# Re-interleaving the start of the MLP: operand sums for the fast matrix product, RMS statistics and first hidden block spread over the Pool, PE, ACT and DVE engines

A Trainium2 kernel in raw Bass, reviewed for correctness before it was run.

## The reference

~~~python
import math
import jax, jax.numpy as jnp
from jax import lax
import numpy as np
D_MODEL = 1024
BATCH = 1
SEQ = 1024
DEPTH = 2
N_MEM = 256
EPS = 1e-6
MLA_HEADS = 8
MLA_NOPE = 64
MLA_ROPE = 32
MLA_V = 64
MLA_Q_RANK = 256
MLA_KV_RANK = 128
ROPE_THETA = 10000.0
Q_BLOCK = 128
SSM_HEADS = 4
SSM_HEADDIM = 64
SSM_INNER = SSM_HEADS * SSM_HEADDIM
SSM_GROUPS = 2
SSM_STATE = 64
SSM_CONV = 4
SSM_CHUNK = 128
SSM_XBC = SSM_INNER + 2 * SSM_GROUPS * SSM_STATE
LRU_WIDTH = 256
LRU_BLOCKS = 4
LRU_BLOCK = LRU_WIDTH // LRU_BLOCKS
LRU_CONV = 4
LRU_C = 8.0
MEM_HEADS = 4
MEM_HEAD_DIM = D_MODEL // MEM_HEADS
D_FF = 4 * D_MODEL
MLA_OUT = MLA_HEADS * MLA_V
MIX_WIDTH = MLA_OUT + SSM_INNER + LRU_WIDTH
IN_SPLITS = (
    MLA_Q_RANK,
    MLA_KV_RANK,
    MLA_ROPE,
    SSM_INNER,
    SSM_INNER,
    SSM_GROUPS * SSM_STATE,
    SSM_GROUPS * SSM_STATE,
    SSM_HEADS,
    LRU_WIDTH,
    LRU_WIDTH,
)
D_IN_PROJ = sum(IN_SPLITS)
kernel_name = "hymba_mla_ssd_rglru_trunk"
def rms_norm(x, g):
    xf = x.astype(jnp.float32)
    y = xf * lax.rsqrt(jnp.mean(xf * xf, axis=-1, keepdims=True) + EPS)
    return (y * g.astype(jnp.float32)).astype(x.dtype)
def split_cols(u, sizes):
    offsets = []
    acc = 0
    for s in sizes[:-1]:
        acc += s
        offsets.append(acc)
    return jnp.split(u, offsets, axis=-1)
def causal_depthwise_conv(x, w, b):
    k_width = w.shape[0]
    s = x.shape[1]
    xp = jnp.pad(x, ((0, 0), (k_width - 1, 0), (0, 0)))
    y = b
    for k in range(k_width):
        y = y + xp[:, k:k + s, :] * w[k]
    return y
def rope_tables(positions):
    half = MLA_ROPE // 2
    inv_freq = ROPE_THETA ** (-jnp.arange(half, dtype=jnp.float32) * 2.0 / MLA_ROPE)
    ang = positions.astype(jnp.float32)[..., None] * inv_freq
    return jnp.cos(ang)[:, :, None, :], jnp.sin(ang)[:, :, None, :]
def apply_rope(x, cos, sin):
    xf = x.astype(jnp.float32)
    half = MLA_ROPE // 2
    x1, x2 = xf[..., :half], xf[..., half:]
    out = jnp.concatenate([x1 * cos - x2 * sin, x2 * cos + x1 * sin], axis=-1)
    return out.astype(x.dtype)
def causal_block_attention(q, k, v, scale):
    b, s, h, dk = q.shape
    dv = v.shape[-1]
    nb = s // Q_BLOCK
    qb = q.reshape(b, nb, Q_BLOCK, h, dk).transpose(1, 0, 2, 3, 4)
    kpos = jnp.arange(s)
    def one_block(args):
        qi, i = args
        sc = jnp.einsum('bqhd,bkhd->bhqk', qi, k).astype(jnp.float32) * scale
        qpos = i * Q_BLOCK + jnp.arange(Q_BLOCK)
        mask = kpos[None, :] <= qpos[:, None]
        sc = jnp.where(mask[None, None], sc, -jnp.inf)
        p = jax.nn.softmax(sc, axis=-1).astype(v.dtype)
        return jnp.einsum('bhqk,bkhd->bqhd', p, v)
    out = lax.map(one_block, (qb, jnp.arange(nb)))
    return out.transpose(1, 0, 2, 3, 4).reshape(b, s, h * dv)
def mla_group(c_q, c_kv, k_rope_raw, cos, sin, q_norm_g, kv_norm_g, w_uq, w_ukv):
    b, s, _ = c_q.shape
    q = (rms_norm(c_q, q_norm_g) @ w_uq).reshape(b, s, MLA_HEADS, MLA_NOPE + MLA_ROPE)
    q_nope, q_rope = q[..., :MLA_NOPE], q[..., MLA_NOPE:]
    q = jnp.concatenate([q_nope, apply_rope(q_rope, cos, sin)], axis=-1)
    kv = (rms_norm(c_kv, kv_norm_g) @ w_ukv).reshape(b, s, MLA_HEADS, MLA_NOPE + MLA_V)
    k_nope, v = kv[..., :MLA_NOPE], kv[..., MLA_NOPE:]
    k_rope = apply_rope(k_rope_raw[:, :, None, :], cos, sin)
    k = jnp.concatenate([k_nope, jnp.broadcast_to(k_rope, (b, s, MLA_HEADS, MLA_ROPE))], axis=-1)
    scale = 1.0 / math.sqrt(MLA_NOPE + MLA_ROPE)
    return causal_block_attention(q, k, v, scale)
def segsum(a):
    t = a.shape[-1]
    a_rep = jnp.broadcast_to(a[..., :, None], a.shape + (t,))
    strict = jnp.tril(jnp.ones((t, t), dtype=bool), -1)
    cs = jnp.cumsum(jnp.where(strict, a_rep, 0.0), axis=-2)
    incl = jnp.tril(jnp.ones((t, t), dtype=bool), 0)
    return jnp.where(incl, cs, -jnp.inf)
def ssd_chunked(x, dt, a_neg, bm, cm):
    b, s, h, p = x.shape
    n = bm.shape[-1]
    nc = s // SSM_CHUNK
    xdt = (x.astype(jnp.float32) * dt[..., None]).reshape(b, nc, SSM_CHUNK, h, p)
    bc = bm.astype(jnp.float32).reshape(b, nc, SSM_CHUNK, h, n)
    cc = cm.astype(jnp.float32).reshape(b, nc, SSM_CHUNK, h, n)
    a = (dt * a_neg).reshape(b, nc, SSM_CHUNK, h).transpose(0, 3, 1, 2)
    a_cum = jnp.cumsum(a, axis=-1)
    lmat = jnp.exp(segsum(a))
    scores = jnp.einsum('bclhn,bcshn->bhcls', cc, bc) * lmat
    y_diag = jnp.einsum('bhcls,bcshp->bclhp', scores, xdt)
    decay_states = jnp.exp(a_cum[..., -1:] - a_cum)
    states = jnp.einsum('bclhn,bhcl,bclhp->bchpn', bc, decay_states, xdt)
    chunk_tot = jnp.pad(a_cum[..., -1], ((0, 0), (0, 0), (1, 0)))
    decay_chunk = jnp.exp(segsum(chunk_tot))
    states = jnp.concatenate([jnp.zeros_like(states[:, :1]), states], axis=1)
    states = jnp.einsum('bhzc,bchpn->bzhpn', decay_chunk, states)[:, :-1]
    y_off = jnp.einsum('bclhn,bchpn,bhcl->bclhp', cc, states, jnp.exp(a_cum))
    return (y_diag + y_off).reshape(b, s, h, p)
def mamba2_group(z, xs, bs, cs, dt_raw, conv_w, conv_b, dt_bias, a_log, d_skip, norm_g):
    b, s, _ = xs.shape
    xbc = jax.nn.silu(causal_depthwise_conv(jnp.concatenate([xs, bs, cs], axis=-1), conv_w, conv_b))
    xs, bs, cs = split_cols(xbc, (SSM_INNER, SSM_GROUPS * SSM_STATE, SSM_GROUPS * SSM_STATE))
    dt = jax.nn.softplus(dt_raw.astype(jnp.float32) + dt_bias.astype(jnp.float32))
    a_neg = -jnp.exp(a_log.astype(jnp.float32))
    xh = xs.reshape(b, s, SSM_HEADS, SSM_HEADDIM)
    rep = SSM_HEADS // SSM_GROUPS
    bm = jnp.repeat(bs.reshape(b, s, SSM_GROUPS, SSM_STATE), rep, axis=2)
    cm = jnp.repeat(cs.reshape(b, s, SSM_GROUPS, SSM_STATE), rep, axis=2)
    y = ssd_chunked(xh, dt, a_neg, bm, cm) + d_skip.astype(jnp.float32)[:, None] * xh.astype(jnp.float32)
    y = y.reshape(b, s, SSM_INNER) * jax.nn.silu(z.astype(jnp.float32))
    yg = y.reshape(b, s, SSM_GROUPS, SSM_INNER // SSM_GROUPS)
    yg = yg * lax.rsqrt(jnp.mean(yg * yg, axis=-1, keepdims=True) + EPS)
    return (yg.reshape(b, s, SSM_INNER) * norm_g.astype(jnp.float32)).astype(xs.dtype)
def lru_combine(c1, c2):
    a1, b1 = c1
    a2, b2 = c2
    return a1 * a2, a2 * b1 + b2
def rglru_group(xr, gate, conv_w, conv_b, w_a, b_a, w_i, b_i, lam):
    b, s, _ = xr.shape
    xr = causal_depthwise_conv(xr, conv_w, conv_b)
    xb = xr.reshape(b, s, LRU_BLOCKS, LRU_BLOCK)
    r = jax.nn.sigmoid(jnp.einsum('bsnd,nde->bsne', xb, w_a) + b_a).reshape(b, s, LRU_WIDTH)
    i = jax.nn.sigmoid(jnp.einsum('bsnd,nde->bsne', xb, w_i) + b_i).reshape(b, s, LRU_WIDTH)
    log_a = -LRU_C * r.astype(jnp.float32) * jax.nn.softplus(-lam.astype(jnp.float32))
    a = jnp.exp(log_a)
    u = jnp.sqrt(-jnp.expm1(2.0 * log_a)) * (i * xr).astype(jnp.float32)
    _, h = lax.associative_scan(lru_combine, (a, u), axis=1)
    return (h * jax.nn.gelu(gate.astype(jnp.float32), approximate=True)).astype(xr.dtype)
def memory_cross_attention(h, m, w_mq, w_mk, w_mv, w_mo):
    b, s, _ = h.shape
    q = (h @ w_mq).reshape(b, s, MEM_HEADS, MEM_HEAD_DIM)
    k = (m @ w_mk).reshape(b, N_MEM, MEM_HEADS, MEM_HEAD_DIM)
    v = (m @ w_mv).reshape(b, N_MEM, MEM_HEADS, MEM_HEAD_DIM)
    sc = jnp.einsum('bshd,bmhd->bhsm', q, k).astype(jnp.float32) / math.sqrt(MEM_HEAD_DIM)
    p = jax.nn.softmax(sc, axis=-1).astype(v.dtype)
    o = jnp.einsum('bhsm,bmhd->bshd', p, v).reshape(b, s, D_MODEL)
    return o @ w_mo
def setup_inputs(seed: int = 0) -> dict:
    key = jax.random.key(seed)
    ks = iter(jax.random.split(key, 64))
    L = DEPTH
    def nrm(shape, scale):
        return jax.random.normal(next(ks), shape, jnp.float32) * scale
    def gain(shape):
        return 1.0 + nrm(shape, 0.02)
    x = nrm((BATCH, SEQ, D_MODEL), 1.0)
    mem = nrm((BATCH, N_MEM, D_MODEL), 1.0)
    offset = jax.random.randint(next(ks), (BATCH, 1), 0, 1024, dtype=jnp.int32)
    positions = offset + jnp.arange(SEQ, dtype=jnp.int32)[None, :]
    dt0 = jnp.exp(jax.random.uniform(next(ks), (L, SSM_HEADS), jnp.float32, math.log(1e-3), math.log(1e-1)))
    ssm_dt_bias = dt0 + jnp.log(-jnp.expm1(-dt0))
    ssm_a_log = jnp.log(jax.random.uniform(next(ks), (L, SSM_HEADS), jnp.float32, 1.0, 16.0))
    a_c = jax.random.uniform(next(ks), (L, LRU_WIDTH), jnp.float32, 0.9, 0.999)
    sig = a_c ** (1.0 / LRU_C)
    lru_lambda = jnp.log(sig) - jnp.log1p(-sig)
    return {
        "x": x,
        "mem": mem,
        "positions": positions,
        "mix_norm_g": gain((L, D_MODEL)),
        "w_in": nrm((L, D_MODEL, D_IN_PROJ), D_MODEL ** -0.5),
        "mla_q_norm_g": gain((L, MLA_Q_RANK)),
        "mla_kv_norm_g": gain((L, MLA_KV_RANK)),
        "mla_w_uq": nrm((L, MLA_Q_RANK, MLA_HEADS * (MLA_NOPE + MLA_ROPE)), MLA_Q_RANK ** -0.5),
        "mla_w_ukv": nrm((L, MLA_KV_RANK, MLA_HEADS * (MLA_NOPE + MLA_V)), MLA_KV_RANK ** -0.5),
        "mla_out_g": gain((L, MLA_OUT)),
        "ssm_conv_w": nrm((L, SSM_CONV, SSM_XBC), SSM_CONV ** -0.5),
        "ssm_conv_b": nrm((L, SSM_XBC), 0.01),
        "ssm_dt_bias": ssm_dt_bias,
        "ssm_a_log": ssm_a_log,
        "ssm_d": gain((L, SSM_HEADS)),
        "ssm_norm_g": gain((L, SSM_INNER)),
        "lru_conv_w": nrm((L, LRU_CONV, LRU_WIDTH), LRU_CONV ** -0.5),
        "lru_conv_b": nrm((L, LRU_WIDTH), 0.01),
        "lru_w_a": nrm((L, LRU_BLOCKS, LRU_BLOCK, LRU_BLOCK), LRU_BLOCK ** -0.5),
        "lru_b_a": nrm((L, LRU_BLOCKS, LRU_BLOCK), 0.01),
        "lru_w_i": nrm((L, LRU_BLOCKS, LRU_BLOCK, LRU_BLOCK), LRU_BLOCK ** -0.5),
        "lru_b_i": nrm((L, LRU_BLOCKS, LRU_BLOCK), 0.01),
        "lru_lambda": lru_lambda,
        "lru_out_g": gain((L, LRU_WIDTH)),
        "w_out": nrm((L, MIX_WIDTH, D_MODEL), MIX_WIDTH ** -0.5),
        "xattn_norm_g": gain((L, D_MODEL)),
        "mem_norm_g": gain((L, D_MODEL)),
        "w_mq": nrm((L, D_MODEL, D_MODEL), D_MODEL ** -0.5),
        "w_mk": nrm((L, D_MODEL, D_MODEL), D_MODEL ** -0.5),
        "w_mv": nrm((L, D_MODEL, D_MODEL), D_MODEL ** -0.5),
        "w_mo": nrm((L, D_MODEL, D_MODEL), D_MODEL ** -0.5),
        "mlp_norm_g": gain((L, D_MODEL)),
        "w_mlp1": nrm((L, D_MODEL, D_FF), D_MODEL ** -0.5),
        "w_mlp2": nrm((L, D_FF, D_MODEL), D_FF ** -0.5),
        "final_norm_g": gain((D_MODEL,)),
    }
def reference(x, mem, positions, mix_norm_g, w_in, mla_q_norm_g, mla_kv_norm_g, mla_w_uq, mla_w_ukv,
              mla_out_g, ssm_conv_w, ssm_conv_b, ssm_dt_bias, ssm_a_log, ssm_d, ssm_norm_g,
              lru_conv_w, lru_conv_b, lru_w_a, lru_b_a, lru_w_i, lru_b_i, lru_lambda, lru_out_g,
              w_out, xattn_norm_g, mem_norm_g, w_mq, w_mk, w_mv, w_mo, mlp_norm_g, w_mlp1, w_mlp2,
              final_norm_g):
    cos, sin = rope_tables(positions)
    for l in range(DEPTH):
        h = rms_norm(x, mix_norm_g[l])
        u = h @ w_in[l]
        c_q, c_kv, k_rope, z, xs, bs, cs, dt_raw, xr, gate = split_cols(u, IN_SPLITS)
        y_mla = mla_group(c_q, c_kv, k_rope, cos, sin, mla_q_norm_g[l], mla_kv_norm_g[l],
                          mla_w_uq[l], mla_w_ukv[l])
        y_ssm = mamba2_group(z, xs, bs, cs, dt_raw, ssm_conv_w[l], ssm_conv_b[l], ssm_dt_bias[l],
                             ssm_a_log[l], ssm_d[l], ssm_norm_g[l])
        y_lru = rglru_group(xr, gate, lru_conv_w[l], lru_conv_b[l], lru_w_a[l], lru_b_a[l],
                            lru_w_i[l], lru_b_i[l], lru_lambda[l])
        y_mix = jnp.concatenate([rms_norm(y_mla, mla_out_g[l]), y_ssm, rms_norm(y_lru, lru_out_g[l])], axis=-1)
        x = x + y_mix @ w_out[l]
        x = x + memory_cross_attention(rms_norm(x, xattn_norm_g[l]), rms_norm(mem, mem_norm_g[l]),
                                       w_mq[l], w_mk[l], w_mv[l], w_mo[l])
        hm = rms_norm(x, mlp_norm_g[l]) @ w_mlp1[l]
        x = x + jnp.square(jax.nn.relu(hm)) @ w_mlp2[l]
    return rms_norm(x, final_norm_g)
_drawn_inputs = setup_inputs
def setup_inputs(seed=0):
    import zlib
    import numpy as np
    out = dict(_drawn_inputs(seed))
    spreads = {}
    factors = {'mla_q_norm_g': 5.213,
     'mla_out_g': 4.166,
     'ssm_conv_b': 8.0,
     'ssm_d': 8.0,
     'ssm_norm_g': 6.07,
     'lru_b_a': 8.0,
     'lru_b_i': 8.0,
     'lru_out_g': 6.107,
     'xattn_norm_g': 8.0,
     'mem_norm_g': 8.0,
     'mlp_norm_g': 2.918,
     'final_norm_g': 2.863}
    for name, (base, spread) in spreads.items():
        noise = np.random.default_rng([zlib.crc32(name.encode()), seed]).standard_normal(out[name].shape)
        drawn = base * np.exp(spread * noise) if base else spread * noise
        out[name] = __import__('jax').numpy.asarray(drawn.astype(out[name].dtype))
    for name, factor in factors.items():
        out[name] = (out[name] * factor).astype(out[name].dtype)
    return out
~~~

## The kernel before

This version passed the check below.

Parts that the change does not touch are left out, as marked.

~~~python
from contextlib import ExitStack
import numpy as np
import concourse.bass as bass
from concourse import mybir
F32 = mybir.dt.float32
F32R = mybir.dt.float32r
I32 = mybir.dt.int32
BF16 = mybir.dt.bfloat16
ALU = mybir.AluOpType
ACT = mybir.ActivationFunctionType
AX = mybir.AxisListType
P = 128
DEPTH = 2
T = 1024
HT = 512
NBLK = T // P
D = 1024
DC = D // P
NMEM = 256
EPS = 1e-6
HEADS, NOPE, ROPE, DV = 8, 64, 32, 64
DQ = NOPE + ROPE
QR, KVR = 256, 128
SH, SP_, SN, SG = 4, 64, 64, 2
SI = SH * SP_
LW = 256
XH, XD = 4, 256
FF = 4096
FFB = 512
NFB = FF // FFB
NFP = 2 * NFB
TILE = 1024
W2_BLK = (0, 2, 3, 1)
NEG = -3.0e38
C_CQ, C_CKV, C_KR, C_Z, C_XS, C_BS, C_CS, C_DT, C_XR, C_GT = (
    int(v) for v in np.cumsum([0, QR, KVR, ROPE, SI, SI, SG * SN, SG * SN, SH, LW]))
T_CQ, T_CKV, T_MISC, T_XR, T_GT, T_Z, T_XS, T_B, T_C = 0, 2, 3, 4, 6, 8, 10, 12, 13
N_IN = 14
R_IN = 0
R_OUT = N_IN // 2
R_X = R_OUT + DC // 2
R_MO = R_X + 3 * DC // 2
R_MLP = R_MO + DC // 2
U_IN, U_OUT = R_IN, R_OUT
U_MO = U_OUT + DC // 2
U_MLP = U_MO + DC // 2
_SMALL = [("mix_g", DC), ("xattn_g", DC), ("mlp_g", DC), ("mem_g", DC), ("q_g", 2), ("kv_g", 1),
# ... lines 48 to 50 left out
SM = {}
# ... lines 52 to 55 left out
NSM = _n
WH = 2 * P + NOPE
PAIRS = HEADS // 2
UNITS = PAIRS * 2 * NBLK
# ... lines 60 to 77 left out
SIDE = side_tasks()
SIDE_NO = {(kind, i): n for n, (_, kind, i) in enumerate(SIDE)}
BY_ACT, BY_DVE = ("Q", "K", "EL", "EA", "RB"), ("Q", "CB", "TR", "Y")
# ... lines 81 to 86 left out
X_ORDER = "qqkvqkvkqvkvqkvkqvkvqkvq"
X_TILES = [(kind, X_ORDER[:n].count(kind)) for n, kind in enumerate(X_ORDER)]
X_NO = {tile: n for n, tile in enumerate(X_TILES)}
X_PAIRS = {"q": (0, 3, 8, 11), "k": (1, 4, 6, 9), "v": (2, 5, 7, 10)}
# ... lines 91 to 93 left out
TWO_PI = (6.28125, 0.0019350051879882812, 3.019916e-07)
# ... lines 95 to 104 left out
def trunk(nc, xT, memT, posb, ropec, small, final_g, wt, wv, wh, lruw, outT):
    ctx = ExitStack()
    base = 16512
    K = 1024
    def at(name, offset, shape, dt=F32):
        return nc.alloc_sbuf_tensor_at(name, shape, dt, offset=base + offset, align_bytes=4)
    def sem(name):
        return ctx.enter_context(nc.semaphore(name))
    with ctx:
        A, B, RAW = 32 * K, 96 * K, 160 * K
        SPL = RAW + 8 * K
        G1 = SPL + 16 * K
        G2 = G1 + 12 * K
        CST = G2 + 8256
# ... lines 119 to 158 left out
        EL = at("EL", G1 + 2 * K, [P, SH, P])
        EA = at("EA", G1 + 4 * K, [P, SH, P])
# ... lines 161 to 198 left out
        ps = ctx.enter_context(nc.psum_tensor("ps", [P, 8, HT], F32))
        def banks(b, n=2):
            return ps[:, b:b + n, :].rearrange("p b t -> p (b t)")
        rope_d = nc.dram_tensor("rope_tables", [P, T], F32, kind="Internal").ap()
        memn_d = nc.dram_tensor("memory_normed", [P, DC, NMEM], F32, kind="Internal").ap()
# ... lines 204 to 333 left out
        SCALE = 1.0 / float(np.sqrt(DQ))
        XSCALE = 1.0 / float(np.sqrt(XD))
        N_MIX, N_CQ, N_CKV, N_LRU, N_XA, N_MLP = range(6)
# ... lines 337 to 347 left out
        with nc.Fori(0, DEPTH) as layer:
            with nc.Block() as block:
                @block.sync
                def _(sp):
# ... lines 352 to 373 left out
                    for c in range(1, PAIRS):
                        if c == 1:
                            for s in range(2):
                                sp.wait_ge(t_ready[s], R_OUT)
                        elif c == 2:
                            sp.wait_ge(ip_ps, 6)
# ... lines 380 to 416 left out
                def _(pool):
                    for s in range(2):
                        pool.sem_inc(raw_free[s], 1)
                    def split(r, s, used, n):
# ... lines 421 to 425 left out
                        pool.tensor_tensor(wsp[:, s, 1, :], raw[:, s, :], wsp[:, s, 0, :].bitcast(F32),
                                           ALU.subtract).then_inc(w_ready[s], 1)
                        pool.wait_ge(w_ready[s], r * 2 + 2)
                        pool.sem_inc(raw_free[s], 1)
                    def low(r, s):
                        pool.wait_ge(w_ready[s], r * 2 + 1)
                        pool.tensor_tensor(wsp[:, s, 1, :], raw[:, s, :], wsp[:, s, 0, :].bitcast(F32),
                                           ALU.subtract).then_inc(w_ready[s], 1)
                        pool.wait_ge(w_ready[s], r * 2 + 2)
                        pool.sem_inc(raw_free[s], 1)
# ... lines 436 to 475 left out
                    for s in range(2):
                        pool.wait_ge(t_ready[s], R_OUT)
                    pool.memset(cz[:, :, :], 0.0).then_inc(m_cz, 1)
                    pool.wait_ge(m_cz, 1)
# ... lines 480 to 499 left out
                    with pool.Fori(R_OUT, R_X) as i:
                        for s in range(2):
                            split(i, s, t_ready[s], i)
                    for n in range(3 * DC):
                        if n < 2:
                            split(R_X, n, t_ready[n], U_MO)
                        else:
                            low(R_X + n // 2, n % 2)
                    for s in range(2):
                        split(R_MO, s, x_done, 3 * DC - 1 + s)
                    with pool.Fori(1, DC // 2) as i:
                        for s in range(2):
                            split(i + R_MO, s, t_ready[s], i + U_MO)
                    for s in range(2):
                        split(R_MLP, s, t_ready[s], U_MLP)
                    def low_sums(k):
                        pool.wait_ge(thi, 4 * k + 4)
                        for j in (2, 3, 0, 1):
                            pool.tensor_tensor(hT[:, j, 1, k, :], hTf[:, j, 1, k, :], hT[:, j, 0, k, :].bitcast(F32),
                                               ALU.subtract).then_inc(tlo, 1)
                    def split_op(i, slot, fill):
                        pool.tensor_tensor(ring[:, slot, 0, :], blk(i), ones[:, 0:1].to_broadcast([P, HT]),
                                           ALU.mult).then_inc(op_ready[slot], 1)
                        pool.wait_ge(op_ready[slot], fill * 2 + 1)
                        pool.tensor_tensor(ring[:, slot, 1, :], blk(i), ring[:, slot, 0, :].bitcast(F32),
                                           ALU.subtract).then_inc(op_ready[slot], 1)
                        pool.wait_ge(op_ready[slot], fill * 2 + 2)
                    def first_second(j):
                        pool.wait_ge(blk_ready[W2_BLK[j]], 16)
                        pool.wait_ge(t_ready[j // 2], U_MLP + 1)
                        split_op(W2_BLK[j], j, 0)
                        pool.sem_inc(blk_free[W2_BLK[j]], 1)
                    low_sums(0)
                    low_sums(1)
                    first_second(0)
                    first_second(1)
                    low_sums(2)
                    low_sums(3)
                    first_second(2)
                    first_second(3)
                    with pool.Fori(1, NFP) as f:
                        def sums(i, out, a, b, op):
                            pool.tensor_tensor(blk(out), blk(a), blk(b), op).then_inc(op_sum, 1)
                            pool.wait_ge(op_sum, f * 4 + (i - 3))
                        def raw_of(i):
                            pool.wait_ge(blk_ready[i], f * 32)
                        raw_of(0)
                        pool.wait_ge(u_done, f * 16 - 10)
                        split_op(0, 0, f * 3 - 2)
                        raw_of(1)
                        pool.wait_ge(u_done, f * 16 - 8)
                        split_op(1, 1, f * 3 - 2)
                        raw_of(3)
                        pool.wait_ge(u_done, f * 16 - 2)
                        split_op(3, 2, f * 3 - 2)
                        raw_of(2)
                        sums(0, 0, 0, 2, ALU.subtract)
                        sums(1, 2, 2, 3, ALU.add)
                        sums(2, 3, 3, 0, ALU.subtract)
                        pool.wait_ge(u_done, f * 16)
                        split_op(3, 3, f * 2 - 1)
                        pool.wait_ge(p_done, f * 7 - 6)
# ... lines 562 to 565 left out
                        pool.sem_inc(blk_free[2], 1)
                        sums(3, 1, 1, 3, ALU.subtract)
                        pool.sem_inc(blk_free[3], 1)
                        pool.wait_ge(p_done, f * 7 - 4)
                        split_op(1, 2, f * 3 - 1)
                        pool.sem_inc(blk_free[1], 1)
                        for j, (done, fill) in enumerate(((5, f * 3), (6, f * 3), (7, f * 3), (4, f * 2))):
                            pool.wait_ge(blk_ready[W2_BLK[j]], f * 32 + 16)
                            pool.wait_ge(p_done, f * 7 - 7 + done)
# ... lines 575 to 577 left out
                def _(pe):
                    def tile3(s, buf, rhs, nk=DC, col=0, width=TILE // DC, cols=T, hooks=None, order=None, part_of=None):
                        w_hi = wsp[:, s, 0, :].rearrange("p (k m) -> p k m", m=width)
                        w_lo = wsp[:, s, 1, :].rearrange("p (k m) -> p k m", m=width)
                        n = min(cols, HT)
                        last = None
                        for at_k, k in list(enumerate(order or range(nk)))[part_of or slice(None)]:
                            if hooks:
                                hooks(at_k)
                            for w, part in ((w_hi, 0), (w_hi, 1), (w_lo, 0)):
                                for half in range(cols // n):
                                    last = pe.matmul(ps[:, 2 * buf + half, 0:n], w[:, k, col:col + P],
                                                     rhs(part, k, half * n, n),
                                                     start=(at_k == 0 and w is w_hi and part == 0),
                                                     stop=(at_k == nk - 1 and w is w_lo))
                        return last
                    def pair(r, u, rhs, cols=T, hooks=None, order=None):
                        for s in range(2):
                            pe.wait_ge(w_ready[s], r * 2 + 2)
                            pe.wait_ge(t_free[s], u + 1)
                            tile3(s, s, rhs, cols=cols, hooks=hooks if s == 0 else None, order=order).then_inc(t_ready[s], 1)
                    def of(h):
                        return lambda part, k, c, n: h[:, part, k, c:c + n]
                    def sum_cols(i, src, bank=7):
                        pe.wait_ge(sum_ready, i + 1)
                        for b in range(NBLK):
                            last = pe.matmul(ps[:, bank, b:b + 1], src[:, b * P:(b + 1) * P], ones[:, 0:1],
                                             start=True, stop=True)
                        last.then_inc(col_ready, 1)
                    def spread(i, bank=4, cols=rcol):
                        pe.wait_ge(rcol_ready, i + 1)
                        for b in range(NBLK):
                            last = pe.matmul(ps[:, bank + b // 4, (b % 4) * P:(b % 4 + 1) * P],
                                             cols[:, b:b + 1].to_broadcast([P, P]), ident[:, :], start=True, stop=True)
                        last.then_inc(bc_ready, 1)
                    def stats(i, src):
                        pe.wait_ge(bc_done, i)
                        sum_cols(i, src)
# ... lines 616 to 631 left out
                    def halves(n, buf, between, free=None):
# ... lines 633 to 637 left out
                        between()
                        tile3(s, buf, of(hA), part_of=slice(4, 8)).then_inc(t_ready[s], 1)
                    def whole(n):
                        s, u = n % 2, n // 2
                        pe.wait_ge(w_ready[s], u * 2 + 2)
                        pe.wait_ge(t_free[s], u + 1)
                        tile3(s, s, of(hA)).then_inc(t_ready[s], 1)
                    pair(0, U_IN, of(hA), hooks=chunk_ready)
                    sum_cols(N_MIX, ss)
# ... lines 647 to 898 left out
                    def xscores(i):
                        if i >= 2:
                            pe.wait_ge(xs_exp, i - 1)
                        for hd in range(XH):
                            if i == 0 and hd == XH - 1:
                                pe.wait_ge(xq_done, DC)
                            for c in range(2):
# ... lines 906 to 923 left out
                        if i % 4 < 3:
                            continue
                        pe.wait_ge(xpt_sb, i + 1)
                        for c in range(DC):
                            k = (i // 4) * DC + c
                            if k >= 2:
                                pe.wait_ge(xo_lo, k - 1)
                            for mc in range(2):
                                last = pe.matmul(ps[:, 6 + c % 2, :], xv[:, mc, c * P:(c + 1) * P],
                                                 xpT[:, 2 * (c // 2) + mc, :], start=(mc == 0), stop=(mc == 1))
                            last.then_inc(xo_ps, 1)
                    pe.wait_ge(xo_lo, 2 * DC)
                    with pe.Fori(0, DC // 2) as i:
                        pair(i + R_MO, i + U_MO, of(hA))
                    def mlp_chunk_ready(k):
                        pe.wait_ge(h_hi, 2 * DC + k + 1)
                        pe.wait_ge(h_lo, 2 * DC + k + 1)
                    for s in range(2):
                        pe.wait_ge(w_ready[s], R_MLP * 2 + 2)
                        pe.wait_ge(t_free[s], U_MLP + 1)
                        if s == 0:
                            tile3(0, 0, of(hB), hooks=mlp_chunk_ready).then_inc(t_ready[0], 1)
                            stats(N_MLP, ss)
                            continue
                        w = wsp[:, s, :, :].rearrange("p a (k m) -> p a k m", m=P)
                        for half in range(2):
                            for k in range(DC):
                                for part, a in ((0, 0), (0, 1), (1, 0)):
                                    last = pe.matmul(ps[:, 2 + half, :], w[:, part, k, :], hB[:, a, k, cols_of(half)],
                                                     start=(k == 0 and part == 0 and a == 0), stop=(k == DC - 1 and part == 1))
                            last.then_inc(t_ready[1] if half else c21_ps, 1)
                    def product(slot, bank, rhs):
                        w = ring[:, slot, :, :].rearrange("p a (k m) -> p a k m", m=P)
                        for k in range(4):
                            for part, a in ((0, 0), (0, 1), (1, 0)):
                                last = pe.matmul(ps[:, bank, :], w[:, part, k, :], rhs(a, k),
                                                 start=(k == 0 and part == 0 and a == 0), stop=(k == 3 and part == 1))
                        last.then_inc(p_done, 1)
                    def plain(rows, half):
                        return lambda a, k: hB[:, a, 4 * rows + k, cols_of(half)]
                    def summed(j):
                        return lambda a, k: hT[:, j, a, k, :]
                    def second_unit(n):
                        m, half, bank = unit2(n)
                        w = ring[:, m // 2, :, :].rearrange("p a (k m) -> p a k m", m=2 * P)
                        for k in range(2):
                            for part, h in ((0, hmh), (0, hml), (1, hmh)):
                                last = pe.matmul(ps[:, bank, :], w[:, part, k, (m % 2) * P:(m % 2 + 1) * P],
                                                 h[k][:, cols_of(half)],
                                                 start=(k == 0 and part == 0 and h is hmh), stop=(k == 1 and part == 1))
                        last.then_inc(u_done, 1)
                    pe.wait_ge(bc_done, N_MLP + 1)
                    for n in range(16):
                        if n in (0, 4):
# ... lines 978 to 982 left out
                        second_unit(n)
                    pe.wait_ge(tlo, 16)
                    with pe.Fori(1, NFP) as f:
                        pe.wait_ge(hm_lo, f * 4)
# ... lines 987 to 1013 left out
                def _(act):
                    link = Chain(act, cha)
                    def softplus_a(i, v, e, l):
# ... lines 1017 to 1019 left out
                        act.activation(l, e, ACT.Ln, bias=ones[:, 0:1]).then_inc(sp_a, 1)
                    def root_of(i, width, out=root[:, :], bank=7):
                        act.wait_ge(col_ready, i + 1)
                        act.activation(out, ps[:, bank, 0:NBLK], ACT.Sqrt, bias=epsc[:, 0:1], scale=1.0 / width)\
# ... lines 1024 to 1080 left out
                    for n in range(6):
# ... lines 1082 to 1086 left out
                        if n == 1:
                            act.wait_ge(k_rot, 1)
                            for hh in range(2):
                                act.activation(kT[0][hh][NOPE:DQ, :], ss[NOPE:DQ, :], ACT.Copy).then_inc(k_rope, 1)
                    smooth(3)
                    for b in range(NBLK):
# ... lines 1093 to 1146 left out
                    for n in range(2):
                        act.activation(hB[:, 0, 6 + n, :], gt_s[:, n, :], ACT.Copy).then_inc(mix_hi, 1)
                    act.wait_ge(mix_col, 1)
                    act.activation(root3[:, 0:2 * NBLK], ps[:, 7, 0:2 * NBLK], ACT.Sqrt, bias=epsc[:, 0:1],
# ... lines 1151 to 1153 left out
                    for n, (k, src) in enumerate(((4, z_s[:, 0, :]), (5, z_s[:, 1, :]), (0, y_mla[:, 0, :]),
                                                  (1, y_mla[:, 1, :]), (2, y_mla[:, 2, :]), (3, y_mla[:, 3, :]))):
                        act.wait_ge(mix_n, n + 1)
                        if n == 2:
                            act.wait_ge(mix_lo, 4)
                        act.activation(hB[:, 0, k, :], src, ACT.Copy).then_inc(mix_hi, 1)
                    def residual_act(i, u, hdst, gain, done):
                        for s in range(2):
# ... lines 1162 to 1178 left out
                    high(2)
                    root_of(N_XA, D)
                    high(3)
                    keep_rstd(N_XA)
                    for n, (kind, c) in enumerate(X_TILES):
                        if 2 <= n < len(X_TILES) - 2:
                            high(n + 2)
                        if kind == "k":
                            act.wait_ge(x_done, n + 1)
                            act.activation(xk[:, c, :], ps[:, 4 + c % 2, 0:NMEM], ACT.Copy).then_inc(xk_done, 1)
                        elif kind == "v" and c % 4 == 3:
                            act.wait_ge(x_done, n + 1)
                            act.activation(xv[:, :, (c // 4) * HT:(c // 4 + 1) * HT], ps[:, 6:8, :], ACT.Copy)\
# ... lines 1192 to 1198 left out
                                                 accum_out=rsum[:, i % 2, hd:hd + 1])
                        ins.then_inc(xs_exp, 1)
                    xexp(0)
                    xexp(1)
                    for i in range(NBLK):
                        act.wait_ge(xpt_ps, i + 1)
                        if i == 4:
                            act.wait_ge(xo_ps, DC)
                        act.activation(xpT[:, :, (i % 4) * P:(i % 4 + 1) * P], banks(4).rearrange("p (c t) -> p c t", t=P),
                                       ACT.Copy).then_inc(xpt_sb, 1)
                        if i + 2 < NBLK:
                            xexp(i + 2)
                        if i % 4 == 3:
                            n = i // 4
                            for c in range(DC):
                                act.wait_ge(xo_ps, n * DC + c + 1)
                                act.activation(hA[:, 0, c, n * HT:(n + 1) * HT], ps[:, 6 + c % 2, :], ACT.Copy).then_inc(xo_hi, 1)
                    for i in range(DC // 2):
                        residual_act(i, U_MO, hB, "mlp_g", 2 * DC)
                    for k in range(4):
                        act.activation(hTf[:, 0, 1, k, :], x[:, k, HT:T], ACT.Copy, scale=g("mlp_g", k)).then_inc(ty, 1)
                    def high_sums(k):
                        for n, j in enumerate((2, 0, 1, 3)):
                            act.wait_ge(tv, 4 * k + n + 1)
                            act.activation(hT[:, j, 0, k, :], hTf[:, j, 1, k, :], ACT.Copy).then_inc(thi, 1)
                    high_sums(0)
                    high_sums(1)
                    root_of(N_MLP, D)
                    high_sums(2)
                    high_sums(3)
                    keep_rstd(N_MLP)
                    def hidden_hi(n, bank, k, half):
                        t = ps[:, bank, :]
                        act.wait_ge(hm_t, n)
                        act.activation(t, t, ACT.Square).then_inc(hm_sq, 1)
                        act.wait_ge(hm_sq, n)
                        act.activation(hmh[k][:, cols_of(half)], t, ACT.Copy).then_inc(hm_hi, 1)
                    for n in range(4):
                        hidden_hi(n + 1, n, n // 2, n % 2)
                    with act.Fori(1, NFP) as f:
                        act.wait_ge(p_done, f * 7 - 6)
                        act.activation(mu[0][:, :], ps[:, 0, :], ACT.Copy).then_inc(p1_kept, 1)
                        act.wait_ge(u_done, f * 16)
                        for n, (bank, k, half) in enumerate(((1, 0, 0), (2, 1, 0), (3, 1, 1), (1, 0, 1))):
                            hidden_hi(f * 4 + (n + 1), bank, k, half)
                @block.vector
                def _(dve):
                    link = Chain(dve, chv)
                    for s in range(2):
                        dve.sem_inc(t_free[s], 1)
                    def softplus_v(i, out, v, e, l):
                        dve.wait_ge(sp_a, i + 1)
                        n = out.shape[-1]
                        u, w = (sq[:, 128:128 + n], sq[:, 192:192 + n])
                        link(dve.tensor_scalar(u, e, 1.0, None, ALU.add))
                        link(dve.tensor_scalar(w, u, -1.0, None, ALU.add))
                        link(dve.tensor_tensor(w, e, w, ALU.subtract))
                        link(dve.reciprocal(u, u))
                        link(dve.tensor_tensor(w, w, u, ALU.mult))
                        link(dve.tensor_tensor(w, w, l, ALU.add))
                        link(dve.scalar_tensor_tensor(out, v, 0.0, w, ALU.max, ALU.add))
                        return out
                    def rcol_of(i, out=rcol[:, :], of=root[:, :]):
                        dve.wait_ge(root_ready, i + 1)
                        dve.reciprocal(out, of).then_inc(rcol_ready, 1)
                    dve.wait_ge(ld_small, 16)
                    for k in range(DC):
                        dve.wait_ge(h_hi, k + 1)
                        dve.scalar_tensor_tensor(hA[:, 1, k, :], x[:, k, :], g("mix_g", k),
                                                 hA[:, 0, k, :].bitcast(F32), ALU.mult, ALU.subtract).then_inc(h_lo, 1)
                    link(dve.memset(ss[:, :], 0.0))
                    for k in range(DC):
                        dve.wait_ge(sq_ready, k + 1)
                        dve.tensor_tensor(ss[:, :], ss[:, :], (sq, rs)[k % 2][:, :], ALU.add).then_inc(sq_used, 1)
                        dve.wait_ge(sq_used, k + 1)
                    dve.sem_inc(sum_ready, 1)
# ... lines 1275 to 1284 left out
                    def take(t, out, buf=None):
                        s, u = t % 2, t // 2
                        dve.wait_ge(t_ready[s], u + 1)
                        dve.tensor_tensor(out, banks(2 * (s if buf is None else buf)), rs[:, :], ALU.mult)\
                            .then_inc(t_free[s], 1)
# ... lines 1290 to 1435 left out
                    for hh in range(2):
                        dve.tensor_copy(kT[1][hh][NOPE:DQ, :], ss[NOPE:DQ, :]).then_inc(k_rope, 1)
                    row_max(0)
                    for n in range(UNITS):
# ... lines 1440 to 1453 left out
                    dve.tensor_tensor(sq[:, :], z_s[:, 0, :], z_s[:, 0, :], ALU.mult).then_inc(mix_sum, 1)
                    dve.tensor_tensor(ss[:, :], z_s[:, 1, :], z_s[:, 1, :], ALU.mult).then_inc(mix_sum, 1)
                    keep_y(2 * PAIRS - 1)
                    dve.wait_ge(y_done, 2 * PAIRS)
                    for n in range(2):
                        dve.wait_ge(mix_hi, n + 1)
                        dve.tensor_tensor(hB[:, 1, 6 + n, :], gt_s[:, n, :], hB[:, 0, 6 + n, :].bitcast(F32),
                                          ALU.subtract).then_inc(mix_lo, 1)
                    dve.wait_ge(mix_root, 1)
                    dve.reciprocal(rcol3[:, :], root3[:, :]).then_inc(mix_rcol, 1)
# ... lines 1464 to 1471 left out
                    for n in range(2):
                        dve.wait_ge(mix_hi, 3 + n)
                        dve.tensor_tensor(hB[:, 1, 4 + n, :], z_s[:, n, :], hB[:, 0, 4 + n, :].bitcast(F32),
                                          ALU.subtract).then_inc(mix_lo, 1)
                    for n in range(2, 4):
                        dve.scalar_tensor_tensor(y_mla[:, n, :], y_mla[:, n, :], g("mla_g", n), banks(4), ALU.mult, ALU.mult)\
                            .then_inc(mix_n, 1)
                    for n in range(4):
                        dve.wait_ge(mix_hi, 5 + n)
                        dve.tensor_tensor(hB[:, 1, n, :], y_mla[:, n, :], hB[:, 0, n, :].bitcast(F32),
                                          ALU.subtract).then_inc(mix_lo, 1)
                    def residual(i, u, hdst, gain, done):
                        for s in range(2):
                            m = i * 2 + s
                            xm = x[:, m, :]
                            dve.wait_ge(t_ready[s], i + u + 1)
                            dve.tensor_tensor(xm, banks(2 * s), xm, ALU.add).then_inc(t_free[s], 1)
                            dve.wait_ge(h_hi, m + done + 1)
                            dve.scalar_tensor_tensor(hdst[:, 1, m, :], xm,
                                                     g(gain, m),
                                                     hdst[:, 0, m, :].bitcast(F32),
                                                     ALU.mult, ALU.subtract).then_inc(h_lo, 1)
                            dve.wait_ge(sq_ready, m + done + 1)
                            dve.tensor_tensor(ss[:, :], ss[:, :], sq[:, :], ALU.add).then_inc(sq_used, 1)
                            dve.wait_ge(sq_used, m + done + 1)
                    link(dve.memset(ss[:, :], 0.0))
                    for i in range(DC // 2):
                        residual(i, U_OUT, hA, "xattn_g", DC)
# ... lines 1500 to 1506 left out
                    dve.wait_ge(mg_hi, 1)
                    dve.tensor_tensor(memg[:, 1, :, :], mem_s[:, :, :], memg[:, 0, :, :].bitcast(F32), ALU.subtract)\
                        .then_inc(mg_lo, 1)
                    rcol_of(N_XA)
# ... lines 1511 to 1520 left out
                    xmax(0)
                    xmax(1)
                    for i in range(NBLK):
                        dve.wait_ge(xs_exp, i + 1)
                        link(dve.reciprocal(rinv[:, i % 2, :], rsum[:, i % 2, :]))
                        dve.tensor_tensor(xprob[:, i % 2, :, :], xprob[:, i % 2, :, :],
                                          rinv[:, i % 2, :].unsqueeze(2).to_broadcast([P, XH, NMEM]), ALU.mult)\
                            .then_inc(xp_n, 1)
                        if i + 2 < NBLK:
                            xmax(i + 2)
                        if i % 4 == 3:
                            n = i // 4
                            for c in range(DC):
                                dve.wait_ge(xo_hi, n * DC + c + 1)
                                dve.tensor_tensor(hA[:, 1, c, n * HT:(n + 1) * HT], ps[:, 6 + c % 2, :],
                                                  hA[:, 0, c, n * HT:(n + 1) * HT].bitcast(F32), ALU.subtract).then_inc(xo_lo, 1)
                    link.restart()
                    link(dve.memset(ss[:, :], 0.0))
                    for i in range(DC // 2):
                        residual(i, U_MO, hB, "mlp_g", 2 * DC)
                    dve.sem_inc(sum_ready, 1)
                    def sums_of(k):
                        t1, t2, t3, t4 = (hTf[:, j, 1, k, :] for j in range(4))
                        dve.wait_ge(ty, k + 1)
                        dve.scalar_tensor_tensor(t3, x[:, k + 4, HT:T], g("mlp_g", k + 4), t1, ALU.mult, ALU.subtract)\
                            .then_inc(tv, 1)
                        dve.scalar_tensor_tensor(t1, x[:, k, 0:HT], g("mlp_g", k), t1, ALU.mult, ALU.subtract).then_inc(tv, 1)
                        dve.wait_ge(tv, 4 * k + 2)
                        dve.scalar_tensor_tensor(t2, x[:, k + 4, HT:T], g("mlp_g", k + 4), t1, ALU.mult, ALU.add)\
                            .then_inc(tv, 1)
                        dve.wait_ge(tv, 4 * k + 3)
                        dve.scalar_tensor_tensor(t4, x[:, k + 4, 0:HT], g("mlp_g", k + 4), t2, ALU.mult, ALU.subtract)\
                            .then_inc(tv, 1)
                    sums_of(0)
                    sums_of(1)
                    rcol_of(N_MLP)
                    sums_of(2)
                    sums_of(3)
                    dve.wait_ge(bc_done, N_MLP + 1)
                    def hidden(bank, half):
                        t = ps[:, bank, :]
                        dve.scalar_tensor_tensor(t, t, 0.0, rs[:, cols_of(half)], ALU.max, ALU.mult).then_inc(hm_t, 1)
                    def hidden_lo(n, bank, k, half):
                        dve.wait_ge(hm_hi, n)
                        dve.tensor_tensor(hml[k][:, cols_of(half)], ps[:, bank, :], hmh[k][:, cols_of(half)].bitcast(F32),
                                          ALU.subtract).then_inc(hm_lo, 1)
                    def accumulate(n, units):
                        m, half, bank = unit2(n)
                        dve.wait_ge(u_done, units)
                        xm = x[:, m, cols_of(half)]
                        dve.tensor_tensor(xm, ps[:, bank, :], xm, ALU.add).then_inc(x_add, 1)
                    dve.wait_ge(t_ready[0], U_MLP + 1)
                    hidden(0, 0)
                    hidden(1, 1)
                    hidden_lo(1, 0, 0, 0)
                    dve.wait_ge(c21_ps, 1)
                    hidden(2, 0)
                    hidden_lo(2, 1, 0, 1)
                    hidden_lo(3, 2, 1, 0)
                    dve.wait_ge(t_ready[1], U_MLP + 1)
                    hidden(3, 1)
                    hidden_lo(4, 3, 1, 1)
                    for n in range(16):
                        accumulate(n, n + 1)
                    with dve.Fori(1, NFP) as f:
                        def combine(out, u, bank, op):
                            dve.tensor_tensor(out, u[:, :], ps[:, bank, :], op).then_inc(c_add, 1)
                        def combined(n):
                            dve.wait_ge(c_add, f * 7 + (n - 7))
                        def products(n):
                            dve.wait_ge(p_done, f * 7 + (n - 7))
                        dve.wait_ge(p1_kept, f)
                        products(2)
                        combine(ps[:, 1, :], mu[0], 1, ALU.add)
                        combined(1)
                        hidden(1, 0)
                        hidden_lo(f * 4 + 1, 1, 0, 0)
                        products(4)
                        combine(mu[0][:, :], mu[0], 3, ALU.add)
                        products(5)
                        combined(2)
                        combine(mu[1][:, :], mu[0], 0, ALU.add)
                        combined(3)
                        combine(ps[:, 2, :], mu[1], 2, ALU.add)
                        combined(4)
                        hidden(2, 0)
                        products(6)
                        combine(mu[0][:, :], mu[0], 3, ALU.subtract)
                        combine(ps[:, 3, :], mu[1], 3, ALU.subtract)
                        combined(6)
                        hidden(3, 1)
# ... lines 1612 to 1623 left out
        with nc.Block() as block:
# ... lines 1625 to 1652 left out
            def _(dve):
                for k in range(DC):
                    dve.wait_ge(f_a, k + 1)
                    if k == 0:
                        dve.tensor_copy(ss[:, :], sq[:, :]).then_inc(f_v, 1)
                    else:
                        dve.tensor_tensor(ss[:, :], ss[:, :], (sq, rs)[k % 2][:, :], ALU.add).then_inc(f_v, 1)
                    dve.wait_ge(f_v, k + 1)
                dve.wait_ge(f_a, DC + 1)
# ... lines 1662 to 1674 left out
def kernel(**inputs):
# ... lines 1676 to 1680 left out
    L = DEPTH
# ... lines 1682 to 1686 left out
    ropec[:, 0] = _np.tile(_np.concatenate([-inv, inv]), P // ROPE)
# ... lines 1688 to 1734 left out
    for name, a in (("xT", xT), ("memT", memT), ("positions", posb), ("rope_freq", ropec), ("small", small),
# ... lines 1736 to 1738 left out
        args.append(nc.dram_tensor(f"in_{name}", a.shape, _mybir.dt.from_np(a.dtype), kind="ExternalInput").ap())
    outT = nc.dram_tensor("outT", (P, DC, T), F32, kind="ExternalOutput").ap()
# ... lines 1741 to 1745 left out
~~~

## The change

The change shortens the start of the MLP, where the MLP norm's statistics, the sums and differences of the normed input for the seven-product scheme, and the first hidden block all compete for the same engines. The column sums are taken before the last chunk of the first tile and the broadcast is done in the middle of the second tile, so that PE does not stand idle for the root and the reciprocal. The last two sums for chunk 2 and the sums for chunk 3 move behind the first hidden values, chunk 3 being formed between the residual adds of the first second-layer units. The low parts of chunk 3 move from Pool to DVE, so Pool can split the second-layer weights sooner.

~~~diff
--- before.py
+++ after.py
@@ -529,15 +529,14 @@
                         pool.wait_ge(t_ready[j // 2], U_MLP + 1)
                         split_op(W2_BLK[j], j, 0)
                         pool.sem_inc(blk_free[W2_BLK[j]], 1)
                     low_sums(0)
-                    low_sums(1)
                     first_second(0)
                     first_second(1)
-                    low_sums(2)
-                    low_sums(3)
+                    low_sums(1)
                     first_second(2)
                     first_second(3)
+                    low_sums(2)
                     with pool.Fori(1, NFP) as f:
                         def sums(i, out, a, b, op):
                             pool.tensor_tensor(blk(out), blk(a), blk(b), op).then_inc(op_sum, 1)
                             pool.wait_ge(op_sum, f * 4 + (i - 3))
@@ -941,14 +940,17 @@
                     for s in range(2):
                         pe.wait_ge(w_ready[s], R_MLP * 2 + 2)
                         pe.wait_ge(t_free[s], U_MLP + 1)
                         if s == 0:
-                            tile3(0, 0, of(hB), hooks=mlp_chunk_ready).then_inc(t_ready[0], 1)
-                            stats(N_MLP, ss)
+                            tile3(0, 0, of(hB), hooks=mlp_chunk_ready, part_of=slice(0, 7))
+                            sum_cols(N_MLP, ss)
+                            tile3(0, 0, of(hB), hooks=mlp_chunk_ready, part_of=slice(7, 8)).then_inc(t_ready[0], 1)
                             continue
                         w = wsp[:, s, :, :].rearrange("p a (k m) -> p a k m", m=P)
                         for half in range(2):
                             for k in range(DC):
+                                if half == 0 and k == 4:
+                                    spread(N_MLP)
                                 for part, a in ((0, 0), (0, 1), (1, 0)):
                                     last = pe.matmul(ps[:, 2 + half, :], w[:, part, k, :], hB[:, a, k, cols_of(half)],
                                                      start=(k == 0 and part == 0 and a == 0), stop=(k == DC - 1 and part == 1))
                             last.then_inc(t_ready[1] if half else c21_ps, 1)
@@ -1216,26 +1218,28 @@
                     for i in range(DC // 2):
                         residual_act(i, U_MO, hB, "mlp_g", 2 * DC)
                     for k in range(4):
                         act.activation(hTf[:, 0, 1, k, :], x[:, k, HT:T], ACT.Copy, scale=g("mlp_g", k)).then_inc(ty, 1)
-                    def high_sums(k):
-                        for n, j in enumerate((2, 0, 1, 3)):
+                    def high_sums(k, part=slice(0, 4)):
+                        for n, j in list(enumerate((2, 0, 1, 3)))[part]:
                             act.wait_ge(tv, 4 * k + n + 1)
                             act.activation(hT[:, j, 0, k, :], hTf[:, j, 1, k, :], ACT.Copy).then_inc(thi, 1)
                     high_sums(0)
+                    root_of(N_MLP, D)
                     high_sums(1)
-                    root_of(N_MLP, D)
-                    high_sums(2)
-                    high_sums(3)
                     keep_rstd(N_MLP)
+                    high_sums(2, slice(0, 2))
                     def hidden_hi(n, bank, k, half):
                         t = ps[:, bank, :]
                         act.wait_ge(hm_t, n)
                         act.activation(t, t, ACT.Square).then_inc(hm_sq, 1)
                         act.wait_ge(hm_sq, n)
                         act.activation(hmh[k][:, cols_of(half)], t, ACT.Copy).then_inc(hm_hi, 1)
-                    for n in range(4):
+                    for n in range(3):
                         hidden_hi(n + 1, n, n // 2, n % 2)
+                    high_sums(2, slice(2, 4))
+                    hidden_hi(4, 3, 1, 1)
+                    high_sums(3)
                     with act.Fori(1, NFP) as f:
                         act.wait_ge(p_done, f * 7 - 6)
                         act.activation(mu[0][:, :], ps[:, 0, :], ACT.Copy).then_inc(p1_kept, 1)
                         act.wait_ge(u_done, f * 16)
@@ -1538,25 +1542,22 @@
                     link(dve.memset(ss[:, :], 0.0))
                     for i in range(DC // 2):
                         residual(i, U_MO, hB, "mlp_g", 2 * DC)
                     dve.sem_inc(sum_ready, 1)
-                    def sums_of(k):
+                    def sum_of(k, n):
                         t1, t2, t3, t4 = (hTf[:, j, 1, k, :] for j in range(4))
-                        dve.wait_ge(ty, k + 1)
-                        dve.scalar_tensor_tensor(t3, x[:, k + 4, HT:T], g("mlp_g", k + 4), t1, ALU.mult, ALU.subtract)\
-                            .then_inc(tv, 1)
-                        dve.scalar_tensor_tensor(t1, x[:, k, 0:HT], g("mlp_g", k), t1, ALU.mult, ALU.subtract).then_inc(tv, 1)
-                        dve.wait_ge(tv, 4 * k + 2)
-                        dve.scalar_tensor_tensor(t2, x[:, k + 4, HT:T], g("mlp_g", k + 4), t1, ALU.mult, ALU.add)\
-                            .then_inc(tv, 1)
-                        dve.wait_ge(tv, 4 * k + 3)
-                        dve.scalar_tensor_tensor(t4, x[:, k + 4, 0:HT], g("mlp_g", k + 4), t2, ALU.mult, ALU.subtract)\
-                            .then_inc(tv, 1)
-                    sums_of(0)
-                    sums_of(1)
+                        a, b, c, t, op = ((k + 4, 1, t1, t3, ALU.subtract), (k, 0, t1, t1, ALU.subtract),
+                                          (k + 4, 1, t1, t2, ALU.add), (k + 4, 0, t2, t4, ALU.subtract))[n]
+                        if n == 0:
+                            dve.wait_ge(ty, k + 1)
+                        elif n >= 2:
+                            dve.wait_ge(tv, 4 * k + n)
+                        dve.scalar_tensor_tensor(t, x[:, a, b * HT:(b + 1) * HT], g("mlp_g", a), c, ALU.mult, op).then_inc(tv, 1)
+                    for n in range(8):
+                        sum_of(n // 4, n % 4)
                     rcol_of(N_MLP)
-                    sums_of(2)
-                    sums_of(3)
+                    sum_of(2, 0)
+                    sum_of(2, 1)
                     dve.wait_ge(bc_done, N_MLP + 1)
                     def hidden(bank, half):
                         t = ps[:, bank, :]
                         dve.scalar_tensor_tensor(t, t, 0.0, rs[:, cols_of(half)], ALU.max, ALU.mult).then_inc(hm_t, 1)
@@ -1576,13 +1577,22 @@
                     dve.wait_ge(c21_ps, 1)
                     hidden(2, 0)
                     hidden_lo(2, 1, 0, 1)
                     hidden_lo(3, 2, 1, 0)
+                    sum_of(2, 2)
+                    sum_of(2, 3)
                     dve.wait_ge(t_ready[1], U_MLP + 1)
                     hidden(3, 1)
                     hidden_lo(4, 3, 1, 1)
                     for n in range(16):
                         accumulate(n, n + 1)
+                        if n in (1, 3, 5, 7):
+                            sum_of(3, n // 2)
+                        elif 9 <= n < 13:
+                            j = (2, 0, 1, 3)[n - 9]
+                            dve.wait_ge(thi, 12 + n - 8)
+                            dve.tensor_tensor(hT[:, j, 1, 3, :], hTf[:, j, 1, 3, :], hT[:, j, 0, 3, :].bitcast(F32),
+                                              ALU.subtract).then_inc(tlo, 1)
                     with dve.Fori(1, NFP) as f:
                         def combine(out, u, bank, op):
                             dve.tensor_tensor(out, u[:, :], ps[:, bank, :], op).then_inc(c_add, 1)
                         def combined(n):
~~~

## The check

The check is the build for the chip, then a run in the instruction-level simulator with its race detector on. The run must end, and the outputs must be finite and agree with the reference within bounds. The ways it can end:

A. it passes
B. a data race: two accesses to the same memory (SBUF, PSUM or DRAM) that nothing orders, a PSUM bank conflict among them
C. a semaphore race: a wait that different increments can meet, or an increment or clear that is not ordered with a wait and can change what the wait sees
D. deadlock or hang: instructions wait on each other for ever, whether the build finds the cycle, the simulator stops, or the run times out
E. NaN or inf turns up in an output or on the way
F. wrong values: finite, but they differ from the reference by more than the check allows
G. a read of memory that was never written or still holds another tile's data, or an access out of bounds
H. the build refuses the kernel: no space, an operand or instruction that the hardware rules do not allow, or a check of the builder such as low-precision accumulation
I. the chip stops the program with an error

## The review, before the run

**Statistics on PE.** `tile3(..., part_of=slice(0, 7))` followed by `slice(7, 8)` keeps `at_k` from the full enumeration. `start` falls only on chunk 0 and `stop` only on chunk 7, and `t_ready[0]` is raised once.
- `sum_cols` writes bank 7 while the open group sits in banks 0 and 1. `spread(N_MLP)` writes banks 4 and 5 while the open group sits in bank 2. No zero region is shared.
- The wait `pe.wait_ge(bc_done, i)` from `stats` is gone. Banks 4 to 7 are still free, because PE has passed `pe.wait_ge(xpt_sb, i + 1)` at i = 7 and `pe.wait_ge(xo_lo, 2 * DC)`, and ACT ran `keep_rstd(N_XA)` earlier in its program.
- `pe.wait_ge(bc_done, N_MLP + 1)` still stands before the second-layer units.

**Deadlock.** The chain runs as follows.
- DVE raises `sum_ready`, then tv reaches 8. ACT does `high_sums(0)` and the root. DVE does `rcol_of`, PE does `spread`, and ACT does `keep_rstd`.
- tv 9 and 10 are raised before DVE waits for `bc_done`. tv 11 and 12 come after `hidden_lo(3, ...)`, which needs only hm_hi 3.
- ACT then takes thi 11 and 12 and `hidden_hi(4, 3, 1, 1)`.
- tv 13 to 16 need only u_done 2, 4, 6 and 8, and the units do not wait for tlo.
- Pool's `low_sums(2)` needs thi 12, which does not depend on Pool's loop. No cycle is found.

**Counts.** tlo receives 12 from Pool and 4 from DVE, which meets `pe.wait_ge(tlo, 16)`. The two engines' increments only have to meet that total. thi is raised by ACT alone, in the order (2, 0, 1, 3). DVE's waits `12 + n - 8` are 13 to 16 in that same order.

**hT and hTf.** DVE overwrites each chunk-3 sum with its low part only after the matching thi. The last DVE readers of t1 and t2 are earlier in the same queue. That is a same-engine write after read, which the old code already had between t3 and t1.

**x, the least trusted place.** The old `sums_of(3)` finished before any residual add. The new `sum_of(3, n // 2)` runs after `accumulate(n, n + 1)` for n = 1, 3, 5, 7, and `accumulate` writes `x[:, m, cols_of(half)]` in place. The chunk-3 sums read:
- n = 1: x[7], second half
- n = 3: x[3], first half
- n = 5: x[7], second half
- n = 7: x[7], first half

The body of `unit2` is not shown, but its order can be recovered.
- Pool frees slot 0 at u_done 6, slot 1 at 8, slot 2 at 14 and slot 3 at 16, with slot `m // 2`. So units 0 to 7 cover m = 0..3.
- PE has special waits at `n in (0, 4)`, and `c21_ps` delivers half 0 early. So units 0 to 3 are half 0 of m = 0..3, and units 4 to 7 are half 1.
- x[7] is therefore not touched before n = 11, and those three reads are safe.
- x[3], first half, is written by n = 3 at the latest, most likely by `accumulate(3, 4)` itself.

The next DVE instruction is `sum_of(3, 1)`, which reads x[3, 0:HT]. For n = 1 it takes neither branch, so no wait stands before it. The add's only signal is `.then_inc(x_add, 1)`, and DVE does not wait for it here.

The Trainium skill's VectorE page says that the drain between DVE instructions does not make a same-engine read after write safe. This kernel otherwise orders such pairs with a semaphore, as in `dve.wait_ge(tv, 4 * k + n)`, `combined(1)` and `link(...)`. The detector should report the write and the read of x[3] as unordered.

Even if they were ordered, t1 of chunk 3 would hold the residual after a partial MLP output instead of the MLP input. t2 and t4 derive from t1, so the products would be wrong too. A wait on `x_add` would not cure it; the read must come before the add.

**Numerics and build.** The operations, dtypes and shapes match ones used before, and `ALU.subtract` into the float32r low part on DVE follows the pattern used for hB.

Chances: A 10, B 71, C 2, D 3, E 1, F 11, G 1, H 1, I 0.

Forecast: B

## The result

The version failed with a data race.

~~~text
RaceCondition: Single-core race (core 0)
READ(x_49) without proper synchronization with prior op WRITE(x_49) which is DVE instruction #497, but this READ is only synchronized with DVE instructions through #491.
Prior Instruction I-7422 : DVE TensorTensor wait:S[u_done]>=4 out=[dt.float32@x_49_set+3072:[[8192, 128], [1, 512]]] in=[dt.float32@ps_set+3584:[[4096, 128], [1, 512]], dt.float32@x_49_set+3072:[[8192, 128], [1, 512]]] op=AluOpType.add  update:S[x_add]++1
Current Instruction I-7423 : DVE TensorScalarPtr out=[dt.float32@hTf_53_set+3584:[[16384, 128], [1, 512]]] in=[dt.float32@x_49_set+3072:[[8192, 128], [1, 512]], dt.float32@sm_120_set+19:[[89, 128], [1, 1]], dt.float32@hTf_53_set+3584:[[16384, 128], [1, 512]]] op0=AluOpType.mult reverse0=False op1=AluOpType.subtract reverse1=False apply_transpose=False is_tensor_scalar_addr=False is_scalar_tensor_tensor=True is_tensor_tensor_scan=False negate_second_output=False  update:S[sum_v]++1
~~~

## The repair

A later version passed the same check. Against the failing version:

~~~diff
--- before.py
+++ after.py
@@ -1579,20 +1579,20 @@
                     hidden_lo(2, 1, 0, 1)
                     hidden_lo(3, 2, 1, 0)
                     sum_of(2, 2)
                     sum_of(2, 3)
                     dve.wait_ge(t_ready[1], U_MLP + 1)
                     hidden(3, 1)
                     hidden_lo(4, 3, 1, 1)
                     for n in range(16):
                         accumulate(n, n + 1)
-                        if n in (1, 3, 5, 7):
-                            sum_of(3, n // 2)
+                        if n in (0, 1, 3, 5):
+                            sum_of(3, (n + 1) // 2)
                         elif 9 <= n < 13:
                             j = (2, 0, 1, 3)[n - 9]
                             dve.wait_ge(thi, 12 + n - 8)
                             dve.tensor_tensor(hT[:, j, 1, 3, :], hTf[:, j, 1, 3, :], hT[:, j, 0, 3, :].bitcast(F32),
                                               ALU.subtract).then_inc(tlo, 1)
                     with dve.Fori(1, NFP) as f:
                         def combine(out, u, bank, op):
                             dve.tensor_tensor(out, u[:, :], ps[:, bank, :], op).then_inc(c_add, 1)
                         def combined(n):
~~~

## Why

**The fault.** The old code called `sums_of(3)` before any second-layer result was added into `x`. The change moves the chunk-3 sums into the `for n in range(16)` loop, after the in-place adds, under `if n in (1, 3, 5, 7):` with `sum_of(3, n // 2)`. At n = 3 the order on DVE is `accumulate(3, 4)`, then `sum_of(3, 1)`.

**What the message names.**
- A row of `x` is 8192 elements, eight chunks of 1024. Offset 3072 with 512 elements is therefore chunk 3, first half.
- The prior instruction waits for `S[u_done]>=4`, which is the wait of `accumulate(3, 4)`. It reads PSUM at 3584 = 7 × 512, bank 7, and writes that half of x[3].
- The current instruction writes `hTf` at 3584. A row of `hTf` is 16384 elements, 4 × 2 × 4 × 512, so index (0, 1, 3) is 2048 + 1536 = 3584. That is t1 of chunk 3.
- Its gain is at `sm` offset 19. `SM` begins with `mix_g` and `xattn_g`, eight columns each, so 19 is column 3 of `mlp_g`. All of this matches `sum_of(3, 1)`, with operands `(k, 0, t1, t1, ALU.subtract)`.

**Why nothing orders them.** In `sum_of`, n = 0 waits on `ty` and n >= 2 waits on `tv`; n = 1 waits on nothing. The add raises only `x_add`, and DVE does not wait for it there.

The number 491 fits too, if waits are not numbered. Counting back from the add at 497 gives `accumulate(2, 3)` 496, `sum_of(3, 0)` 495, `accumulate(1, 2)` 494, `accumulate(0, 1)` 493, `hidden_lo(4, 3, 1, 1)` 492 and `hidden(3, 1)` 491. DVE last learned of its own progress through `hm_hi` 4, which ACT raises after waiting for `hm_t` 4, the increment of `hidden(3, 1)`.

**A second harm behind the race.** The read also stands on the wrong side of the add in code order. t1 needs the MLP input. After the add, x[3] first half also holds a partial MLP output. t2 is formed from t1 and t4 from t2, so the error would spread. The run stopped at the race, so no values were compared.

**The repair.** The lines that cure it are `if n in (0, 1, 3, 5):` and `sum_of(3, (n + 1) // 2)`.
- `sum_of(3, 0)` now follows add 0.
- `sum_of(3, 1)` follows add 1, so it reads x[3] first half two adds before add 3 writes it. What remains is add 3's write after that read on the same engine, and the check does not report this pair.
- `sum_of(3, 2)` follows add 3 and `sum_of(3, 3)` follows add 5. Both read chunk 7, and the passing run shows that neither read is disturbed.

This restores the right value and does not merely silence the detector. A wait on `x_add` before `sum_of(3, 1)` would probably have removed the message but kept the wrong operand (not run).

Moving `sum_of(3, 0)` from n = 1 to n = 0 makes room for the second sum and keeps the order t3 before t1. `sum_of(3, 3)` at n = 5 instead of 7 was not needed by this message.

The earlier `sum_cols`, the `spread` inside the second tile, the reordered `low_sums`, `high_sums` with `part`, and the low parts on DVE are untouched by the repair and passed with it.

**Not settled.** The body of `unit2` is not printed. The message shows one entry of its order: add 3 takes bank 7 into x[3] first half.

## On a chip

Yes, it would do harm: by code order the read takes x[3] after the add, so most or all of t1 would be formed from the wrong residual. The Trainium skill's VectorE page reports that a copy of the tail of a tile which the previous instruction had just written, with no semaphore between, saw the last columns stale. A read of the whole half-chunk, as here, is not measured there, so whether some columns would still hold the old, right value is open. No chip run is shown; this rests on the code order and that page.

## The review in hindsight

The review forecast B and named the pair that the tool reports: `accumulate(3, 4)` writing x[3] first half and `sum_of(3, 1)` reading it.

The deciding step was to list which part of `x` each delayed sum reads and compare it with the order of the in-place adds. That order had to be recovered without `unit2`, from Pool's waits `f * 16 - 10`, `f * 16 - 8`, `f * 16 - 2` and `f * 16` and from PE's split at `n in (0, 4)`. The message confirms the placement for n = 3.

The second step was to see that n = 1 takes neither branch in `sum_of`, so no wait could cover the pair.

It also said that a wait on `x_add` would not be a cure and that the read must come before the add. The repair does exactly that. The parts it closed as safe, the PSUM groups, the `tlo` total and the deadlock chain, all pass in the repaired version. No real flaw shows.

## What to carry to other kernels

When a computation is delayed into a loop that updates its input in place, list the slice that each delayed read takes and the trip that overwrites that slice, and keep a read that needs the old value ahead of that trip, checking what orders the two. Here one half-chunk collided while, by the unit order recovered from Pool's waits, the other three reads came before any add to their chunk. On the same engine, TensorE's matmuls aside, program order is not enough for a read after a write; look for a wait or an explicit drain on each branch, including the one that has none. Before adding such a wait, ask which value the read needs, because ordering it after the update can leave the wrong operand in place.
